# A change to a kernel

A Trainium2 kernel in raw Bass. Each change is traced through the code before it is run; then its result is given, and at the end why.

## The inputs

From the reference program:

~~~python
D_MODEL = 1024
BATCH = 1
SEQ = 256
DEPTH = 1
GRID_W = 64
CTX_LEN = 256
MLA_HEADS = 8
MLA_Q_RANK = 256
MLA_KV_RANK = 256
MLA_NOPE = 64
MLA_ROPE = 32
MLA_V = 64
MLA_SCALE = (MLA_NOPE + MLA_ROPE) ** -0.5
Q_BLOCK = 128
RET_HEADS = 4
RET_DK = 128
RET_DV = 128
RET_CHUNK = 128
D_FF = 2816
CONV_WIDTH = 3
ROPE_BASE = 10000.0
EPS = 1e-6
MLA_WIDTH = MLA_HEADS * MLA_V
RET_WIDTH = RET_HEADS * RET_DV
MIX_WIDTH = MLA_WIDTH + RET_WIDTH
IN_SIZES = (MLA_Q_RANK, MLA_KV_RANK, MLA_ROPE, RET_HEADS * RET_DK, RET_HEADS * RET_DK, RET_WIDTH, RET_WIDTH)
IN_SPLITS = tuple(int(v) for v in np.cumsum(IN_SIZES)[:-1])
IN_COLS = int(sum(IN_SIZES))
CHUNK = 64
D_MIX = D_MODEL
SWA_HEAD_DIM = 64
SWA_HEADS = (D_MIX // 2) // SWA_HEAD_DIM
SWA_KV_HEADS = 2
SWA_WIDTH = SWA_HEADS * SWA_HEAD_DIM
SWA_KV_WIDTH = SWA_KV_HEADS * SWA_HEAD_DIM
WINDOW = 128
WINDOW_CHUNKS = WINDOW // CHUNK
HGRN_HEAD_DIM = 128
HGRN_WIDTH = D_MIX - SWA_WIDTH
D_IN = sum(IN_SIZES_2)
MEM_LEN = 256
def setup_inputs(seed=0):
    out = dict(first_inputs(seed))
    for name, value in second_inputs(seed + 1).items():
        if name != "x":
            out[name + "_2"] = value
    return out
def setup_inputs(seed=0):
    import zlib
    import numpy as np
    out = dict(_drawn_inputs(seed))
    spreads = {}
    factors = {'g_norm1': 7.161,
     'g_q': 8.0,
     'g_kv': 8.0,
     'g_ret': 8.0,
     'g_norm2': 6.408,
     'conv_b': 6.005,
     'sinks_2': 64.0,
     'hgrn_lb_2': 5.966}
    for name, (base, spread) in spreads.items():
        noise = np.random.default_rng([zlib.crc32(name.encode()), seed]).standard_normal(out[name].shape)
        drawn = base * np.exp(spread * noise) if base else spread * noise
        out[name] = __import__('jax').numpy.asarray(drawn.astype(out[name].dtype))
    for name, factor in factors.items():
        out[name] = (out[name] * factor).astype(out[name].dtype)
    return out
~~~

## The kernel

This version passes the check below. Parts that the changes do not touch are left out, as marked.

~~~python
import math
from contextlib import ExitStack
import concourse.bass as bass
import numpy as np
from concourse import mybir
F32 = mybir.dt.float32
F32R = mybir.dt.float32r
U32 = mybir.dt.uint32
ALU = mybir.AluOpType
ACT = mybir.ActivationFunctionType
AX_X = mybir.AxisListType.X
P = 128
D = 1024
KD = D // P
T = 2
# ... lines 16 to 23 left out
RH, RD = 4, 128
# ... lines 25 to 33 left out
UNIT = 1024
NRAW = 6
NSPLIT = 3
C_ID = 0
C_SEL = C_ID + 128
C_ONES = C_SEL + 2
C_RCOS = C_ONES + 128
# ... lines 41 to 43 left out
C_WEXP = C_MSIN + T * ROPE
C_PF = C_WEXP + 4
C_PB = C_PF + 512
C_XF = C_PB + 512
C_XB = C_XF + 256
C_E1 = C_XB + 256
C_SWA = C_E1
# ... lines 51 to 53 left out
def constants():
# ... lines 55 to 71 left out
    row = np.arange(P)
# ... lines 73 to 81 left out
    for t in range(T):
# ... lines 83 to 85 left out
        at = C_SWA + t * P
# ... lines 87 to 91 left out
VEC = {}
VEC_GROUPS = (
# ... lines 94 to 102 left out
        VEC[_name] = (_g, _at, _n)
# ... lines 104 to 108 left out
def plan_panels(a):
    out = []
    def add(name, kind, matrix, c0, cols, kt=KD, nk=2):
        out.append((name, kind, kt, nk, cols, [(0, cols, matrix, c0)]))
    def ada(ps):
        for p in ps:
            add(f"ada{p}", "sum" if p in SUMMED else "ada", a["w_ada"], 512 * p, 512)
# ... lines 116 to 163 left out
for _name, _, _n in NORMS:
    SUMS_BEFORE[_name] = _sums
    _sums += T * _n
POWS = ["x1", "ctx", "cq", "mem", "ckv", "ckvc", "ret", "x2", "final", "hgrn",
        "mixpost", "xpre", "xpost", "ffnpre", "ffnpost"]
POW = {name: n for n, name in enumerate(POWS)}
POW_COLS = {"ret": 8, "hgrn": 8, "final": 4}
ROUNDS = ([("mla", t, h) for t in range(T) for h in range(MLA_H)]
          + [("swa", t, h) for t in range(T) for h in range(SWA_H)]
# ... lines 173 to 181 stand in the diff
MLA_PANELS = (6, 7, 8, 9)
FILLERS = {"mla": tuple(f"ada{p}" for p in MLA_PANELS), "swa": ("ih", "gh", "wv0"), "x": ()}
# ... lines 184 to 195 left out
def group_of(r):
    kind, t, h = r
    per = 2 if kind == "x" else 8
# ... lines 199 to 209 stand in the diff
    for name, n in START_ORDER:
        _, kind, kt, nk, cols, sources = by_name[name]
        add_unit(name, n * nk, nk, cols, sources, kind)
    started = {name for name, _ in START_ORDER}
    for name, kind, kt, nk, cols, sources in panels:
        if kind == "sum" or name in started:
            continue
        for n, k0 in enumerate(LATE_FIRST.get(name, range(0, kt, nk))):
            add_unit(name, k0, nk, cols, sources, kind)
            for _ in range(SUMS_BESIDE.get((name, n), 0)):
                add_unit(*sums.pop(0))
# ... lines 221 to 230 stand in the diff
    with ExitStack() as ctx:
        base = (nc.sbuf_base + 63) // 64 * 64
        at = [base]
        top = [0]
        def sb(name, shape, dt=F32):
            nbytes = (int(np.prod(shape[1:])) * 4 + 31) // 32 * 32
            t = nc.alloc_sbuf_tensor_at(name, shape, dt, offset=at[0])
            at[0] += nbytes
            top[0] = max(top[0], at[0])
            return t
        raw = [sb(f"raw{i}", [P, UNIT]) for i in range(NRAW)]
        w_hi = [sb(f"w_hi{i}", [P, UNIT], F32R) for i in range(NSPLIT)]
        w_lo = [sb(f"w_lo{i}", [P, UNIT], F32R) for i in range(NSPLIT)]
        res = sb("res", [P, T, D])
        row = sb("row", [P, T, D])
# ... lines 246 to 252 left out
        k0 = sb("k0", [P, C_RCOS])
# ... lines 254 to 278 left out
        at[0] = prob_at
        diag = sb("diag", [P, TOK])
        r2 = sb("r2", [P, TOK])
        at[0] = prob_at
        rstate = sb("rstate", [P, 2, 512])
        rtmp = sb("rtmp", [P, 2, 512])
        at[0] = epoch
        gate = sb("gate", [P, 2, D])
        c_parts_at = at[0]
        c_parts = sb("c_parts", [P, KD, P], F32R)
        at[0] = c_parts_at
        late_sum = sb("late_sum", [P, 2, 512])
        assert at[0] == c_parts_at + 4 * KD * P
        csilu = sb("csilu", [P, 2, KD])
        modrow = sb("modrow", [P, 2, 512])
        k1 = sb("k1", [P, C_E1 - C_RCOS])
        g_ret = sb("g_ret", [P, 512])
        lgam = sb("lgam", [P, 8])
# ... lines 297 to 304 left out
        vrow = [sb(f"vrow{g}", [P, P]) for g in range(len(VEC_GROUPS))]
        in_ctx = sb("in_ctx", [P, T, D])
        at[0] = shared
# ... lines 308 to 313 left out
        at[0] = after_hc
# ... lines 315 to 319 left out
        after_rows = at[0]
        at[0] = after_hc
# ... lines 322 to 324 left out
        assert at[0] <= after_rows
        at[0] = after_rows
        rv_row = sb("rv_row", [P, T, 512])
        sgate = sb("sgate", [P, T, 512])
# ... lines 329 to 334 stand in the diff
        xi_b = sb("xi_b", [P, RH, TOK])
        xi = (xi_f, xi_b)
        bn = sb("bn", [P, T, RH, 6])
        mv = sb("mv", [P, T, RH, 2])
        at[0] = h_at
        rqT = sb("rqT", [P, RH, TOK])
        rkT = sb("rkT", [P, RH, TOK])
        qT = sb("qT", [P, MLA_H, TOK])
        at[0] = epoch + 4 * (C_END - C_E1 + 3 * D)
# ... lines 344 to 350 left out
        at[0] = epoch
# ... lines 352 to 373 left out
        end = at[0]
        at[0] = qs_at
        sxqT = sb("sxqT", [P, KD, TOK])
        at[0] = qs_at
        mix_row = sb("mix_row", [P, T, D])
        at[0] = end
        Vx = sb("Vx", [P, T, D])
        assert at[0] >= ffn_end
        KxT = sb("KxT", [P, KD, TOK])
        assert top[0] <= nc.sbuf_usable_end, (top[0], nc.sbuf_usable_end)
        bank = [ctx.enter_context(nc.psum_tensor(f"bank{i}", [P, 512], F32)) for i in range(8)]
        def sem(name):
            return ctx.enter_context(nc.semaphore(name))
# ... lines 387 to 392 stand in the diff
        act_step = sem("act_step")
        dve_step = sem("dve_step")
        in_c = sem("in_c")
        in_vec = sem("in_vec")
        in_conv = sem("in_conv")
        in_ident = sem("in_ident")
        in_k1 = sem("in_k1")
        in_decay = sem("in_decay")
        in_mem = sem("in_mem")
        in_ctxx = sem("in_ctxx")
        in_x = sem("in_x")
# ... lines 404 to 409 left out
        csilu_ready = sem("csilu_ready")
        c_hi_ready = sem("c_hi_ready")
        c_lo_ready = sem("c_lo_ready")
# ... lines 413 to 423 left out
        wctx_ready = sem("wctx_ready")
        decay_ready = sem("decay_ready")
# ... lines 426 to 451 left out
        place, uses = {}, [0] * 8
# ... lines 453 to 458 left out
        def ps(name):
            return bank[place[name][0]]
        def free(ins, name):
            ins.then_inc(freed[place[name][0]], 1)
# ... lines 463 to 465 left out
        def multiplied(eng, i):
            group, _, last = group_of(ROUNDS[i])
# ... lines 468 to 471 left out
        vec_src = {}
# ... lines 473 to 481 left out
        def unit_view(t, u):
            _, _, nk, cols, _ = units[u]
            return t[:, 0:nk * cols]
# ... lines 485 to 489 left out
        def released(eng, u):
            if u in ends:
                ready(eng, ("end", units[u][0]))
            else:
                eng.wait_ge(w_used, inner[u])
# ... lines 495 to 540 left out
        def turn_gain(name, k):
# ... lines 542 to 545 left out
            gain = {"mem": "g_mem_2", "cq": "g_q", "ckv": "g_kv", "ckvc": "g_kv", "mix": "g_mix_pre_2",
                    "xpre": "g_x_pre_2", "ffnpre": "g_ffn_pre_2"}[name]
            return vec(gain, k), None
        NORM_ROWS = ["x1", "ctx", "cq", "mem", "ckv", "ckvc", "x2", "mix"]
        ROWS_BY_DVE = {name: sum(T if WIDTH.get(m, D) == 256 else 1 for m in NORM_ROWS[:n + 1])
                       for n, name in enumerate(NORM_ROWS)}
        ROWS_BY_ACT = {name: sum(WIDTH.get(m, D) == D for m in NORM_ROWS[:n + 1]) for n, name in enumerate(NORM_ROWS)}
        RES = {"wout": 4, "down": 8, "final": 10, "mixpost": 14, "xpost": 18, "ffnpost": 22}
        BEFORE = {"xpre": "mixpost", "ffnpre": "xpost"}
        def rows_scaled(eng, name):
# ... lines 556 to 562 stand in the diff
            def claim(name, b):
                if uses[b]:
                    pe.wait_ge(freed[b], uses[b])
                place[name] = (b, uses[b])
                uses[b] += 1
                return bank[b]
            def fill(ins, name):
                ins.then_inc(filled[place[name][0]], 1)
# ... lines 571 to 578 left out
            def three(o, xh, xl, yh, yl, first, last, skip=False):
                pe.matmul(o, xh, yh, start=first, stop=False, skip_group_check=skip)
                pe.matmul(o, xh, yl, start=False, stop=False, skip_group_check=skip)
                return pe.matmul(o, xl, yh, start=False, stop=last, skip_group_check=skip)
            def panel(name, outs, step, before=None):
                _, kind, kt, nk, cols, _ = next(x for x in panels if x[0] == name)
                place[("end", name)] = place[outs[-1]]
                for u in units_of[name]:
                    first_k = units[u][1]
# ... lines 588 to 594 stand in the diff
                    final = u == last_unit[name]
                    begin = u == first_unit[name]
                    for use in outs:
                        for kk in range(nk):
                            k = first_k + kk
                            ins = step(k, use, hi[:, kk, :], lo[:, kk, :], begin and kk == 0, final and kk == nk - 1)
                        if final:
                            fill(ins, use)
                    if not final:
                        ins.then_inc(w_used, 1)
                    yield
            def run(steps):
                for _ in steps:
                    pass
# ... lines 609 to 622 left out
                def step(k, use, hi, lo, first, last):
                    t = use[1]
                    if t >= T and ctx_before is not None:
                        ctx_before(k)
                    sh, sl = (xh, xl) if t < T else ctxT
                    s = slice((t % T) * P, (t % T + 1) * P)
                    return three(ps(use)[:, 0:hi.shape[1]], sh[:, k, s], sl[:, k, s], hi, lo, first, last)
# ... lines 630 to 639 left out
                def step(k, use, hi, lo, first, last):
                    for n in range(2):
                        c = (2 * use[1] + n) * P
                        o = ps(use)[:, n * TOK:(n + 1) * TOK]
                        f = first and n == 0
                        pe.matmul(o, hi[:, c:c + P], xh[:, k, :], start=f, stop=False, skip_group_check=True)
                        pe.matmul(o, hi[:, c:c + P], xl[:, k, :], start=False, stop=False, skip_group_check=True)
                        ins = pe.matmul(o, lo[:, c:c + P], xh[:, k, :], start=False, stop=last,
                                        skip_group_check=True)
                    return ins
                yield from panel(name, outs, step, before)
            def turn(name, wait_src=None, pairs=None, banks=None):
                src = turn_src(name)
                kt = next(x[1] for x in TURNS if x[0] == name)
                if name in UNSCALED:
                    pass
                elif wait_src is None:
                    rows_scaled(pe, name)
                else:
                    wait_src()
                for p in pairs or range(kt // 2):
                    use = ("turn", name, p)
                    o = claim(use, banks[p % 2] if banks else next_small())
                    if name in UNSCALED:
                        pe.wait_ge(res_ready, RES[BEFORE[name]] - 2 * T + T * (p // 2 + 1))
                    for kk in range(2):
                        for t in range(T):
                            c = (kk * T + t) * P
                            ins = pe.transpose(o[:, c:c + P], src(t, 2 * p + kk), ident)
                    fill(ins, use)
# ... lines 670 to 677 left out
            def turn_vectors(g, b=None):
                n = vcol[g].shape[1]
                o = claim(("vec", g), next_small() if b is None else b)
                if g == 0:
                    pe.wait_ge(in_c, 16 * 2)
                elif g == 1:
                    pe.wait_ge(in_vec, 16 * 10)
                else:
                    pe.wait_ge(in_conv, 16 * 4)
                fill(pe.transpose(o[:, 0:n], vrow[g][0:n, :], ident[0:n, 0:n]), ("vec", g))
            turn_vectors(0)
# ... lines 689 to 704 stand in the diff
                for j in range(4):
                    ins = pe.matmul(o[:, 2 * j:2 * j + 2], m[:, j * P:(j + 1) * P], ones[:, 0:2], start=True, stop=True)
                fill(ins, use)
            def ada_spread(p, b=None):
                emptied(pe, (f"ada{p}", 0))
                use = ("spread", p)
                o = claim(use, next_small() if b is None else b)
                m = modrow[:, ADA_ORDER.index(p) % 2, :]
                for j in range(4):
                    ins = pe.matmul(o[:, 2 * j:2 * j + 2], m[:, j * P:(j + 1) * P], sel_col, start=True, stop=True)
                fill(ins, use)
            def cq_steps():
                use = ("cq", 0)
                claim(use, 4)
                def step(k, use, hi, lo, first, last):
                    for t in range(T):
                        x = slice(t * P, (t + 1) * P)
                        ins = three(ps(use)[:, t * TOK:(t + 1) * TOK], hT_hi[:, k, x], hT_lo[:, k, x], hi, lo,
# ... lines 723 to 761 stand in the diff
            rv = rows_steps("rv", hT_hi, hT_lo, None, cT, b=0)
            next(rv)
            turn("mem")
            run(rv)
            rows_panel("rq", hT_hi, hT_lo, b=4)
            for name, b in (("cq", 6), ("ckv", 7), ("ckvc", 0)):
# ... lines 768 to 770 left out
            for what, src in (("rk", rk_row), ("rq", rq_row)):
# ... lines 772 to 849 left out
            def attend(kind, work=()):
                rounds = [r for r in ROUNDS if r[0] == kind]
                start = ROUND[rounds[0]]
                def score(r):
                    i = ROUND[r]
                    _, t, h = r
# ... lines 856 to 881 left out
                def times_values(r):
                    i = ROUND[r]
                    _, t, h = r
                    group, at_, last = group_of(r)
# ... lines 886 to 890 left out
                    nk = key_tiles(kind, t)
# ... lines 892 to 936 left out
            def ffn(up, down, pre, gen):
                if pre in UNSCALED:
                    turn(pre)
                first = cols_steps(f"{up}0", hT_hi, hT_lo, turn_before(pre))
# ... lines 941 to 976 left out
            def step(k, use, hi, lo, first, last):
                c = slice(use[1] * P, (use[1] + 1) * P)
                o = ps(use)[:, 0:TOK]
                pe.matmul(o, hi[:, c], hT_hi[:, k, :], start=first, stop=False)
                pe.matmul(o, hi[:, c], hT_lo[:, k, :], start=False, stop=False)
                return pe.matmul(o, lo[:, c], hT_hi[:, k, :], start=False, stop=last)
            run(panel("kva", [("kva", 1), ("kva", 0)], step))
            def swa_work():
# ... lines 985 to 1007 left out
                first, second = place[("ih", 0)][0], place[("gh", 0)][0]
# ... lines 1009 to 1103 left out
            def x_work():
# ... lines 1105 to 1108 left out
                next(wo0)
                yield
            wo0 = rows_steps("wo0", hT_hi, hT_lo, turn_before("xo"), b=2)
            attend("x", x_work())
            next(wo0)
            turn("xo", lambda: crossed(1), range(2, 4), (4, 5))
            run(wo0)
            rows_panel("wo1", hT_hi, hT_lo, b=0)
            side[0] = 1
            ffn("gu", "dn", "ffnpre", 1)
# ... lines 1119 to 1142 stand in the diff
                    sp.wait_ge(gate_zero, 1)
                    sp.dma_start(gate[0:1, 0, :], a["b_ada"][2 * D:3 * D].partition_broadcast(1)).then_inc(in_gate, 16)
                    sp.dma_start(gate[0:1, 1, :], a["b_ada"][5 * D:6 * D].partition_broadcast(1)).then_inc(in_gate, 16)
            for p in range(2):
                sp.wait_ge(res_ready, RES["ffnpost"] - 2 * T + T * p + 1)
                sp.dma_start(out[0, 0:P, 512 * p:512 * p + 512], res[:, 0, 512 * p:512 * p + 512]).then_inc(stored, 16)
            sp.wait_ge(stored, 16 * 2 * T)
# ... lines 1150 to 1155 stand in the diff
                w = POW_COLS.get(name, T)
                pool.wait_ge(var_ready, n + 1)
                pool.tensor_tensor(rstd[:, n, 0:w], var[:, n, 0:w], mhalf[:, 0:w], ALU.pow).then_inc(rstd_ready, 1)
        @block.scalar
        def _(act):
            steps = [0]
            def step(ins):
                steps[0] += 1
                ins.then_inc(act_step, 1)
            def settle():
                act.wait_ge(act_step, steps[0])
            fed = [0]
            def feed(name, held=0):
                feed_units(reach(last_unit[name] + 1 if name else 0, held))
            def feed_units(stop):
# ... lines 1171 to 1177 stand in the diff
                    if n >= NSPLIT:
                        released(act, split_units[n - NSPLIT])
                    act.activation(unit_view(w_hi[n % NSPLIT], u), unit_view(raw[u % NRAW], u),
# ... lines 1181 to 1197 stand in the diff
                    act.wait_ge(ssq_ready, squares[0])
                act.activation(junk[:, 0:src.shape[1]], src, ACT.Square,
                               accum_out=square_column(name, part, t)).then_inc(ssq_ready, 1)
                squares[0] += 1
            def scale_row(name, src, dst):
                act.wait_ge(rstd_ready, POW[name] + 1)
                act.activation(dst, src, ACT.Copy, scale=rstd[:, POW[name], 1:2]).then_inc(row_ready_act, 1)
            def turn(name, after=None, pairs=None):
                kt, scaled = next(x[1:3] for x in TURNS if x[0] == name)
                hi, _, c = turn_dst(name)
                limit = reach(last_unit[after] + 1, 1) if after else 0
                for p in pairs or range(kt // 2):
                    if p != 1:
                        feed_one(limit)
                    use = ("turn", name, p)
                    dst = hi[:, 2 * p:2 * p + 2, c:c + TOK]
                    if scaled:
                        emptied(act, use)
                        act.activation(dst, fbuf[:, p % 2, :, :], ACT.Copy).then_inc(turn_hi, 1)
                    else:
                        ready(act, use)
                        act.activation(dst, ps(use)[:, :].rearrange("p (k t) -> p k t", k=2),
                                       ACT.Copy).then_inc(turn_hi, 1)
# ... lines 1221 to 1226 stand in the diff
            act.wait_ge(csilu_ready, 2)
# ... lines 1228 to 1234 stand in the diff
                n = ADA_ORDER.index(p)
                if n >= 2:
# ... lines 1237 to 1266 stand in the diff
            feed("cq")
            use = ("cq", 0)
# ... lines 1269 to 1271 left out
            for t in range(T):
                square("cq", 0, t, cq_row[:, t, :])
            feed_one()
            act.wait_ge(in_decay, 16)
            step(act.activation(lgam[:, :], lgam[:, :], ACT.Exp))
# ... lines 1277 to 1279 left out
            act.wait_ge(in_k1, 16)
            for d in range(2):
                for h in range(RH):
                    act.activation(wctx[:, d, h, :], k1[:, C_WEXP - C_RCOS + 2 * d:C_WEXP - C_RCOS + 2 * d + 2],
                                   ACT.Exp, scale=lgam[:, 4 * d + h:4 * d + h + 1]).then_inc(wctx_ready, 1)
# ... lines 1285 to 1303 left out
            for t in range(2 * T):
                use = ("rv", t)
                ready(act, use)
                dst = rv_row if t < T else rvc_row
                free(act.activation(dst[:, t % T, :], ps(use)[:, :], ACT.Copy), use)
            for h in range(RH):
                act.wait_ge(decay_ready, h + 1)
                act.activation(decay[:, h, :, :], decay[:, h, :, :], ACT.Exp).then_inc(decay_exp_ready, 1)
            feed("rq")
            ready(act, ("end", "rv"))
            for h in range(RH):
                for d in range(2):
                    c = (C_XF, C_XB)[d] - C_RCOS
                    act.activation(xi[d][:, h, :], k1[:, c:c + TOK], ACT.Exp,
                                   scale=lgam[:, 4 * d + h:4 * d + h + 1]).then_inc(xi_ready, 1)
# ... lines 1319 to 1372 left out
            def attend(kind, events={}):
# ... lines 1374 to 1377 left out
                def exponentials(r):
                    i = ROUND[r]
                    _, t, h = r
# ... lines 1381 to 1461 left out
            act.activation(mix_row[:, 1, :], row[:, 1, :], ACT.Copy, scale=rs12[:, 1:2]).then_inc(row_ready_act, 1)
# ... lines 1463 to 1577 left out
            for p in range(2):
                act.wait_ge(res_ready, RES["ffnpost"] - 2 * T + T * p + 2)
                act.dma_start(out[0, P:2 * P, 512 * p:512 * p + 512],
                              res[:, 1, 512 * p:512 * p + 512]).then_inc(stored, 16)
        @block.vector
        def _(dve):
            steps = [0]
            def step(ins):
                steps[0] += 1
                ins.then_inc(dve_step, 1)
            def settle():
                dve.wait_ge(dve_step, steps[0])
            fed = [0]
            def feed(name, held=0):
                feed_units(reach(last_unit[name] + 1 if name else 0, held))
            def accumulate(u):
                name, k0, nk, cols, _ = units[u]
                chunk = int(name[3:])
                acc = sum_of(chunk)
                dve.wait_ge(raw_landed[u % NRAW], landed[u])
                for k in range(k0, k0 + nk):
# ... lines 1599 to 1605 left out
                    else:
# ... lines 1607 to 1609 left out
                        ins = dve.tensor_scalar(acc, w, csilu[:, 0, 0:1], None, ALU.mult)
                    if k < k0 + nk - 1:
                        step(ins)
                ins.then_inc(unit_ready, 1)
            def feed_units(stop):
                while fed[0] < min(stop, len(units)):
                    u = fed[0]
# ... lines 1617 to 1624 stand in the diff
                    dve.tensor_tensor(unit_view(w_lo[n % NSPLIT], u), unit_view(raw[u % NRAW], u),
                                      unit_view(w_hi[n % NSPLIT], u).bitcast(F32), ALU.subtract).then_inc(unit_ready, 1)
            def variance(name):
                c, w, parts = SUMS_BEFORE[name], WIDTH[name], PARTS[name]
                n = POW[name]
                dve.wait_ge(ssq_ready, c + T * parts)
                if parts == 1:
                    dve.tensor_scalar(var[:, n, 0:T], ssq[:, c:c + T], 1.0 / w, EPS, ALU.mult,
                                      ALU.add).then_inc(var_ready, 1)
                    return
                m = T * parts // 2
                step(dve.tensor_tensor(sums[:, 0:m], ssq[:, c:c + m], ssq[:, c + m:c + 2 * m], ALU.add))
                settle()
                ins = dve.tensor_scalar(var[:, n, 0:T], sums[:, 0:T], 1.0 / w, EPS, ALU.mult, ALU.add)
                if parts == 4:
                    step(ins)
                    settle()
                    step(dve.reciprocal(sums[:, 4:6], var[:, n, 0:T]))
                    settle()
                    step(dve.tensor_tensor(sums[:, 6:8], sums[:, 2:4], sums[:, 4:6], ALU.mult))
                    settle()
                    ins = dve.tensor_scalar(var[:, n, T:2 * T], sums[:, 6:8], 1.0 / w, EPS, ALU.mult, ALU.add)
                ins.then_inc(var_ready, 1)
            def scale_rows(name, srcs, dsts):
                dve.wait_ge(rstd_ready, POW[name] + 1)
                for t in range(len(srcs)):
                    dve.tensor_scalar(dsts[t], srcs[t], rstd[:, POW[name], t:t + 1], None, ALU.mult).then_inc(row_ready, 1)
            def turn(name, after=None, pairs=None, between=None):
                kt, scaled = next(x[1:3] for x in TURNS if x[0] == name)
                hi, lo, c = turn_dst(name)
# ... lines 1655 to 1681 left out
                for n, p in enumerate(ps_):
# ... lines 1683 to 1685 left out
                    if p in (1, 2):
                        feed_units(min(fed[0] + 1, limit))
                    if between is not None and n == 0:
                        between()
            def columns(g):
                ready(dve, ("vec", g))
                n = vcol[g].shape[1]
# ... lines 1693 to 1698 stand in the diff
                                  csilu[:, i, :].unsqueeze(2).broadcast_to([P, KD, 32]),
                                  c_parts[:, :, 64 * i:64 * i + 32].bitcast(F32), ALU.subtract).then_inc(c_lo_ready, 1)
            feed(None)
            def spread(p):
                use = ("spread", p)
                ready(dve, use)
                b = vec("b_ada")
                o = ps(use)[:, 0:8].rearrange("p (j c) -> p j c", c=2)
# ... lines 1707 to 1711 left out
            def gain_column(n, scale, g, uses, some=slice(0, KD)):
                for use in uses:
                    emptied(dve, use)
                settle()
                step(dve.scalar_tensor_tensor(acol[:, n, some], scale[:, some], 1.0, vec(g)[:, some], ALU.add,
                                              ALU.mult))
            def gains_of(p):
                some = slice(4 * p, 4 * p + 4)
# ... lines 1720 to 1748 stand in the diff
            emptied(dve, ("vec", 1))
            lb = vec("hgrn_lb_2")
            step(dve.tensor_tensor(lbc[:, 0, :], lb[:, 0:HH], lb[:, HH:2 * HH], ALU.max))
            settle()
# ... lines 1753 to 1773 left out
            def rope_ret(use, t, dst):
# ... lines 1775 to 1777 left out
                for i, c in enumerate((C_RCOS, C_RSIN)):
# ... lines 1779 to 1785 left out
                    tmp.append(rtmp[:, i, :].rearrange("p (h b d) -> p h b d", b=2, d=64))
                settle()
                emptied(dve, use)
                A, B = tmp
                o = dst[:, t, :].rearrange("p (h b d) -> p h b d", b=2, d=64)
                turn_pairs(o[:, :, 0, :], o[:, :, 1, :], A[:, :, 0, :], A[:, :, 1, :], B[:, :, 0, :],
                           B[:, :, 1, :]).then_inc(ret_row_ready, 1)
# ... lines 1793 to 1798 stand in the diff
            dve.wait_ge(in_k1, 16)
            for t in range(T):
                rope_ret(("rk", t), t, rk_row)
            feed_units(min(fed[0] + 1, reach(last_unit["ckvpe"] + 1)))
            dve.wait_ge(wctx_ready, 8)
            for t in range(T):
                use = ("rk", T + t)
                ready(dve, use)
                for d, dst in enumerate((rkf, rkb)):
# ... lines 1808 to 1819 left out
            for t in range(T):
                emptied(dve, ("ckvpe", t))
                step(rope_mla(kpe_row[:, t:t + 1, :], t, 1))
                settle()
            feed_units(fed[0] + 1)
# ... lines 1825 to 1827 left out
            settle()
            step(dve.reciprocal(lbc[:, 3, :], lbc[:, 3, :]))
            settle()
# ... lines 1831 to 1846 stand in the diff
                rope_ret(("rq", t), t, rq_row)
            for name in ("cq", "ckv", "ckvc"):
                feed_units(fed[0] + 1)
                turn(name)
            feed_units(min(reach(last_unit["rg"] + 1), last_unit["ukv1"] + 1))
# ... lines 1852 to 1855 left out
            dve.wait_ge(decay_exp_ready, RH)
            for h in range(RH):
                use = ("ratt", h)
                ready(dve, use)
                dst = decay[:, h, :, :].rearrange("p a b -> p (a b)")
                free(dve.scalar_tensor_tensor(dst, ps(use)[:, :], RET_SCALE, dst, ALU.mult, ALU.mult), use)
            feed_units(min(reach(last_unit["uq0"] + 1), last_unit["ukv1"] + 1))
            dve.wait_ge(xi_ready, 2 * RH)
# ... lines 1864 to 1900 left out
            for t in range(T):
                emptied(dve, ("ret", t))
                dve.tensor_tensor(row[:, t, 512:], row[:, t, 512:], sgate[:, t, :], ALU.mult).then_inc(ret_out_ready, 1)
# ... lines 1904 to 1923 left out
            def attend(kind, events={}):
# ... lines 1925 to 1927 left out
                def maxima(r):
                    i = ROUND[r]
                    _, t, h = r
# ... lines 1931 to 1976 left out
            def divide(r):
                kind, t, _ = r
                group, n, _ = group_of(r)
# ... lines 1980 to 2002 left out
            def gated(name, g):
                for p in range(2):
                    feed(f"{name}{p}", p)
                    for t in range(T):
# ... lines 2007 to 2012 left out
                        dve.tensor_tensor(res[:, t, c], res[:, t, c], o, ALU.add).then_inc(res_ready, 1)
                        if name == "down":
                            dve.wait_ge(res_ready, RES["down"] - 2 * T + T * p + t + 1)
                            dve.tensor_tensor(row[:, t, c], res[:, t, c], g_final[:, c], ALU.mult).then_inc(xg_ready, 1)
# ... lines 2017 to 2071 left out
            dve.tensor_scalar(mix_row[:, 0, :], row[:, 0, :], rs12[:, 0:1], None, ALU.mult).then_inc(row_ready, 1)
# ... lines 2073 to 2166 left out
            for t in range(T):
                emptied(dve, ("ho", t))
                dve.tensor_tensor(row[:, t, 512:], row[:, t, 512:], hg[:, t, :], ALU.mult).then_inc(hgrn_out_ready, 1)
            turn("o2", None, range(2, 4))
            def postnorm(name, panel_name, n):
# ... lines 2172 to 2184 left out
                for p in range(2):
                    c = slice(512 * p, 512 * p + 512)
                    for t in range(T):
                        emptied(dve, (f"{panel_name}{p}", t))
                        dve.scalar_tensor_tensor(res[:, t, c], row[:, t, c], rstd[:, POW[name], t:t + 1],
                                                 res[:, t, c], ALU.mult, ALU.add).then_inc(res_ready, 1)
# ... lines 2191 to 2253 left out
~~~

## The check

Each version is built for the chip and then run in the instruction-level simulator with its race detector on. The run must end, and the outputs must be finite and agree with the reference within bounds. A version can fail by a data race, a semaphore race, a deadlock, NaN or inf, wrong values, a read of memory that it has not written, or a refusal by the build. The simulator fills memory that was never written with NaN and refuses most reads of bytes that still belong to an earlier tile. The race detector takes semaphore waits and drains, with what follows from them, as order. Queue order serves between TensorE's matmuls and transposes, except in the row-tile case below; on another engine it does not order a compute instruction's write after an earlier compute instruction's read, whatever the distance. It also counts as data races, when nothing orders them, two engines on one PSUM bank and 32-partition quadrant, reads included; two matmuls from different row tiles of one tiling mode into one bank and quadrant; and two Pool instructions in which different Q7 cores both read or both write the same 16 partitions, the cores being counted from each operand's start partition. A wait on an engine's compute instruction covers its earlier compute instructions. Most reads of SBUF or PSUM bytes last written under another tensor's name are refused, padding included.

## Change 1, to the kernel above

~~~diff
--- before.py
+++ after.py
@@ -173,9 +173,9 @@
           + [("x", t, 2 * g + h) for g in range(XH // 2) for t in range(T) for h in range(2)])
 ROUND = {r: n for n, r in enumerate(ROUNDS)}
 ADA_ORDER = [0, 2, 1, 3]
-START_ORDER = ([("ada0", n) for n in range(4)] + [("ada2", n) for n in range(4)]
-               + [("cq", 0), ("ada1", 0), ("ada1", 1), ("ada1", 2), ("rk", 0), ("ada1", 3)]
-               + [("ada3", n) for n in range(4)] + [("rk", 1), ("cq", 1), ("rk", 2), ("rk", 3)])
+START_ORDER = ([(f"ada{p}", n) for p in ADA_ORDER for n in range(4)]
+               + [("cq", 0), ("rk", 0), ("rk", 1), ("cq", 1), ("rk", 2), ("rk", 3)])
+DIRECT = (("ada0", 0), ("ada0", 1), ("ada1", 0), ("ada3", 0))
 def key_tiles(kind, t):
     return {"mla": 4, "swa": t + 1, "x": 2}[kind]
 UNSCALED = ("xpre", "ffnpre")
@@ -199,11 +199,12 @@
     return (kind, t, h // per), h % per, h % per == per - 1
 def build(nc, a, const, out):
     panels = plan_panels(a)
-    units, units_of, summed = [], {name: [] for name, *_ in panels}, []
+    units, units_of, summed, direct = [], {name: [] for name, *_ in panels}, [], []
     def add_unit(name, k0, nk, cols, sources, kind):
         units_of[name].append(len(units))
         units.append((name, k0, nk, cols, sources))
         summed.append(kind == "sum")
+        direct.append((name, k0 // nk) in DIRECT)
     sums = [(name, k0, nk, cols, sources, kind) for p in SUMMED for name, kind, kt, nk, cols, sources in panels
             if name == f"ada{p}" for k0 in range(0, kt, nk)]
     by_name = {x[0]: x for x in panels}
@@ -221,10 +222,12 @@
     assert not sums
     last_unit = {name: us[-1] for name, us in units_of.items()}
     first_unit = {name: us[0] for name, us in units_of.items()}
-    split_units = [u for u in range(len(units)) if not summed[u]]
+    split_units = [u for u in range(len(units)) if not summed[u] and not direct[u]]
+    ready_count = np.cumsum([not d for d in direct]).tolist()
+    direct_count = np.cumsum(direct).tolist()
     split_of = {u: n for n, u in enumerate(split_units)}
     ends = set(last_unit.values())
-    inner = np.cumsum([u not in ends and not summed[u] for u in range(len(units))]).tolist()
+    inner = np.cumsum([u not in ends and not summed[u] and not direct[u] for u in range(len(units))]).tolist()
     def reach(u, held=0):
         n = sum(x < u for x in split_units) + NSPLIT - 1 - held
         return split_units[min(n, len(split_units) - 1)] + 1
@@ -329,6 +332,8 @@
         decay = sb("decay", [P, RH, T, TOK])
         after_ret = at[0]
         at[0] = after_rows
+        c_full = sb("c_full", [P, KD, P])
+        at[0] = after_rows
         kT = sb("kT", [P, MLA_H, 2 * TOK])
         assert at[0] <= after_ret
         at[0] = after_ret
@@ -387,6 +392,9 @@
         raw_landed = [sem(f"raw_landed{i}") for i in range(NRAW)]
         w_hi_ready = sem("w_hi_ready")
         unit_ready = sem("unit_ready")
+        direct_used = sem("direct_used")
+        c_full_zero = sem("c_full_zero")
+        c_full_ready = sem("c_full_ready")
         w_used = sem("w_used")
         filled = [sem(f"filled{i}") for i in range(8)]
         freed = [sem(f"freed{i}") for i in range(8)]
@@ -556,7 +564,10 @@
             eng.wait_ge(row_ready, ROWS_BY_DVE[name])
             if WIDTH.get(name, D) == D:
                 eng.wait_ge(row_ready_act, ROWS_BY_ACT[name])
-        landed = {}
+        landed, _count = {}, [0] * NRAW
+        for u, x in enumerate(units):
+            _count[u % NRAW] += 16 * len(x[4])
+            landed[u] = _count[u % NRAW]
         block = ctx.enter_context(nc.Block())
         @block.tensor
         def _(pe):
@@ -588,7 +599,7 @@
                     if before is not None:
                         for k in range(first_k, first_k + nk):
                             before(k)
-                    pe.wait_ge(unit_ready, u + 1)
+                    pe.wait_ge(unit_ready, ready_count[u])
                     slot = split_of[u] % NSPLIT
                     hi = unit_view(w_hi[slot], u).rearrange("p (k n) -> p k n", k=nk)
                     lo = unit_view(w_lo[slot], u).rearrange("p (k n) -> p k n", k=nk)
@@ -689,16 +700,39 @@
             def ada_steps(p, b):
                 name = f"ada{p}"
                 use = (name, 0)
-                claim(use, b)
-                def step(k, use, hi, lo, first, last):
-                    pe.matmul(ps(use)[:, :], c_parts[:, k, :], hi, start=first, stop=False)
-                    return pe.matmul(ps(use)[:, :], c_parts[:, k, :], lo, start=False, stop=last)
-                yield from panel(name, [use], step)
+                o = claim(use, b)
+                place[("end", name)] = place[use]
+                us = units_of[name]
+                for u in us:
+                    first_k, nk = units[u][1:3]
+                    if direct[u]:
+                        pe.wait_ge(c_full_ready, 2)
+                        pe.wait_ge(raw_landed[u % NRAW], landed[u])
+                        w = unit_view(raw[u % NRAW], u).rearrange("p (k n) -> p k n", k=nk)
+                        for kk in range(nk):
+                            k = first_k + kk
+                            ins = pe.matmul(o[:, :], c_full[:, k, :], w[:, kk, :], start=k == 0, stop=k == KD - 1)
+                        ins.then_inc(direct_used, 1)
+                    else:
+                        pe.wait_ge(c_lo_ready, 2)
+                        pe.wait_ge(unit_ready, ready_count[u])
+                        slot = split_of[u] % NSPLIT
+                        hi = unit_view(w_hi[slot], u).rearrange("p (k n) -> p k n", k=nk)
+                        lo = unit_view(w_lo[slot], u).rearrange("p (k n) -> p k n", k=nk)
+                        for kk in range(nk):
+                            k = first_k + kk
+                            pe.matmul(o[:, :], c_parts[:, k, :], hi[:, kk, :], start=k == 0, stop=False)
+                            ins = pe.matmul(o[:, :], c_parts[:, k, :], lo[:, kk, :], start=False, stop=k == KD - 1)
+                        if u == us[-1]:
+                            fill(ins, use)
+                        else:
+                            ins.then_inc(w_used, 1)
+                    yield
             def sum_spread(p, b=None):
                 use = ("spread", p)
                 o = claim(use, next_small() if b is None else b)
                 m = sum_of(p)
-                pe.wait_ge(unit_ready, last_unit[f"ada{p}"] + 1)
+                pe.wait_ge(unit_ready, ready_count[last_unit[f"ada{p}"]])
                 if p in (4, 5, 10, 11):
                     fill(pe.matmul(o[:, :], ones, m, start=True, stop=True), use)
                     return
@@ -723,39 +757,34 @@
                                     first and t == 0, last, True)
                     return ins
                 yield from panel("cq", [use], step, turn_before("x1"))
-            pe.wait_ge(c_lo_ready, 2)
             cT = (hcT_hi, hcT_lo)
-            ada0, ada2 = ada_steps(0, 0), ada_steps(2, 1)
+            ada0, ada2, ada1, ada3 = (ada_steps(p, n) for n, p in enumerate(ADA_ORDER))
             next(ada0)
-            turn_vectors(1)
+            next(ada0)
             run(ada0)
+            turn_vectors(1, 5)
             next(ada2)
             next(ada2)
             ada_spread(0, 5)
+            turn("x1", None, range(2), (6, 7))
             run(ada2)
-            turn("x1", None, range(2), (6, 7))
+            next(ada1)
             ada_spread(2, 5)
+            run(ada1)
+            next(ada3)
+            turn("ctx", None, range(2), (6, 7))
+            ada_spread(1, 5)
+            run(ada3)
+            turn("x1", None, range(2, 4), (6, 7))
             cq = cq_steps()
             next(cq)
-            ada1 = ada_steps(1, 5)
-            next(ada1)
-            next(ada1)
-            turn("ctx", None, range(2), (6, 7))
-            next(ada1)
+            ada_spread(3, 5)
             rk = rows_steps("rk", hT_hi, hT_lo, turn_before("x1"), cT, b=0, ctx_before=turn_before("ctx"))
             next(rk)
-            run(ada1)
-            ada3 = ada_steps(3, 6)
-            next(ada3)
-            next(ada3)
-            ada_spread(1, 7)
-            run(ada3)
-            turn("x1", None, range(2, 4), (7, 5))
-            ada_spread(3, 6)
+            turn("ctx", None, range(2, 4), (6, 7))
             next(rk)
-            turn("ctx", None, range(2, 4), (7, 5))
             for g in range(2, len(VEC_GROUPS)):
-                turn_vectors(g, 6)
+                turn_vectors(g, 5)
             run(cq)
             run(rk)
             rows_panel("ckvpe", hT_hi, hT_lo, None, cT, b=4)
@@ -1119,24 +1148,34 @@
         @block.sync
         def _(sp):
             count = [0] * NRAW
+            for t in range(T):
+                sp.dma_start(res[:, t, :], a["x"][t * P:(t + 1) * P, :]).then_inc(in_x, 16)
             for u, (name, k0, nk, cols, sources) in enumerate(units):
                 slot = u % NRAW
                 if u >= NRAW:
-                    sp.wait_ge(unit_ready, u - NRAW + 1)
+                    v = u - NRAW
+                    if direct[v]:
+                        sp.wait_ge(direct_used, direct_count[v])
+                    else:
+                        sp.wait_ge(unit_ready, ready_count[v])
                 dst = unit_view(raw[slot], u).rearrange("p (k n) -> p k n", k=nk)
                 for c0, width, matrix, m0 in sources:
                     src = matrix[k0 * P:(k0 + nk) * P, m0:m0 + width].rearrange("(k p) n -> p k n", p=P)
                     sp.dma_start(dst[:, :, c0:c0 + width], src).then_inc(raw_landed[slot], 16)
                     count[slot] += 16
-                landed[u] = count[slot]
+                assert landed[u] == count[slot]
                 if u == last_unit["ada2"]:
                     sp.dma_start(in_ctx[:, :, :], a["ctx"].rearrange("(t p) d -> p t d", p=P)).then_inc(in_ctxx, 16)
-                if u == first_unit["rk"]:
+                if u == last_unit["ada0"]:
+                    for name, _ in VEC_GROUPS[1]:
+                        g, r, n = VEC[name]
+                        sp.dma_start(vrow[g][r:r + n, :], vec_src[name]).then_inc(in_vec, 16)
+                if u == last_unit["ada1"]:
                     for group, done in ((2, in_conv), (3, in_conv)):
                         for name, _ in VEC_GROUPS[group]:
                             g, r, n = VEC[name]
                             sp.dma_start(vrow[g][r:r + n, :], vec_src[name]).then_inc(done, 16)
-                if u == last_unit["ada3"] + 1:
+                if u == units_of["rk"][1]:
                     sp.dma_start(lgam[:, :], a["ret_decay"].partition_broadcast(P)).then_inc(in_decay, 16)
                     sp.dma_start(k1[:, :], const[:, C_RCOS:C_E1]).then_inc(in_k1, 16)
                     sp.dma_start(g_ret[:, :], a["g_ret"].partition_broadcast(P)).then_inc(in_gains, 16)
@@ -1150,6 +1189,7 @@
         @block.gpsimd
         def _(pool):
             pool.memset(mhalf[:, :], -0.5).then_inc(mhalf_ready, 1)
+            pool.memset(c_full[:, :, :], 0.0).then_inc(c_full_zero, 1)
             pool.memset(gate[:, :, :], 0.0).then_inc(gate_zero, 1)
             pool.wait_ge(mhalf_ready, 1)
             for n, name in enumerate(POWS):
@@ -1171,7 +1211,7 @@
                 while fed[0] < min(stop, len(units)):
                     u = fed[0]
                     fed[0] += 1
-                    if summed[u]:
+                    if summed[u] or direct[u]:
                         continue
                     n = split_of[u]
                     act.wait_ge(raw_landed[u % NRAW], landed[u])
@@ -1181,17 +1221,13 @@
                                    ACT.Copy).then_inc(w_hi_ready, 1)
             def feed_one(stop=None):
                 n = fed[0]
-                while summed[n]:
+                while summed[n] or direct[n]:
                     n += 1
                 feed_units(n + 1 if stop is None else min(n + 1, stop))
             for name, _ in VEC_GROUPS[0]:
                 g, r, n = VEC[name]
                 act.dma_start(vrow[g][r:r + n, :], vec_src[name]).then_inc(in_c, 16)
             act.dma_start(k0[:, :], const[:, 0:C_RCOS]).then_inc(in_ident, 16)
-            for name, _ in VEC_GROUPS[1]:
-                g, r, n = VEC[name]
-                act.dma_start(vrow[g][r:r + n, :], vec_src[name]).then_inc(in_vec, 16)
-            act.dma_start(res[:, :, :], a["x"].rearrange("(t p) d -> p t d", p=P)).then_inc(in_x, 16)
             squares = [0]
             def square(name, part, t, src):
                 if squares[0]:
@@ -1221,6 +1257,8 @@
             def halves_of(use, dst):
                 ready(act, use)
                 free(act.activation(dst, ps(use)[:, :].rearrange("p (k t) -> p k t", k=2), ACT.Copy), use)
+            act.wait_ge(in_x, 16 * T)
+            square("x1", 0, 0, res[:, 0, :])
             emptied(act, ("vec", 0))
             act.activation(csilu[:, 0, :], vec("c"), ACT.Silu).then_inc(csilu_ready, 1)
             act.activation(csilu[:, 1, :], vec("c_ctx"), ACT.Silu).then_inc(csilu_ready, 1)
@@ -1228,7 +1266,7 @@
             for i in range(2):
                 act.activation(c_parts[:, :, 64 * i:64 * i + 32],
                                csilu[:, i, :].unsqueeze(2).broadcast_to([P, KD, 32]), ACT.Copy).then_inc(c_hi_ready, 1)
-            feed(None)
+            square("x1", 0, 1, res[:, 1, :])
             def ada(p):
                 use = (f"ada{p}", 0)
                 ready(act, use)
@@ -1237,30 +1275,27 @@
                     ready(act, ("spread", ADA_ORDER[n - 2]))
                 free(act.activation(modrow[:, n % 2, :], ps(use)[:, :], ACT.Copy), use)
             feed_units(4)
-            act.wait_ge(in_x, 16)
-            square("x1", 0, 0, res[:, 0, :])
-            feed_units(5)
-            square("x1", 0, 1, res[:, 1, :])
+            scale_row("x1", res[:, 1, :], row[:, 1, :])
             feed_units(6)
             ada(0)
             feed_units(8)
-            scale_row("x1", res[:, 1, :], row[:, 1, :])
+            act.wait_ge(in_ctxx, 16)
+            square("ctx", 0, 0, in_ctx[:, 0, :])
             feed_units(10)
             ada(2)
+            square("ctx", 0, 1, in_ctx[:, 1, :])
+            feed_units(11)
             turn("x1", None, range(2))
-            feed_units(11)
-            act.wait_ge(in_ctxx, 16)
-            square("ctx", 0, 0, in_ctx[:, 0, :])
-            square("ctx", 0, 1, in_ctx[:, 1, :])
             feed_units(12)
             scale_row("ctx", in_ctx[:, 1, :], in_ctx[:, 1, :])
+            feed_units(14)
+            ada(1)
             turn("ctx", None, range(2))
-            feed_units(16)
-            ada(1)
-            feed("ada3")
+            feed_units(17)
             ada(3)
+            feed_units(18)
             turn("x1", None, range(2, 4))
-            feed_one()
+            feed_units(19)
             turn("ctx", None, range(2, 4))
             ready(act, ("turn", "x1", 3))
             act.dma_start(row[:, :, :], a["mem_2"].rearrange("(t p) d -> p t d", p=P)).then_inc(in_mem, 16)
@@ -1617,8 +1652,10 @@
                     fed[0] += 1
                     if summed[u]:
                         if units[u][1]:
-                            dve.wait_ge(unit_ready, u)
+                            dve.wait_ge(unit_ready, ready_count[u] - 1)
                         accumulate(u)
+                        continue
+                    if direct[u]:
                         continue
                     n = split_of[u]
                     dve.wait_ge(w_hi_ready, n + 1)
@@ -1693,6 +1730,10 @@
                 free(dve.tensor_copy(vcol[g][:, :], ps(("vec", g))[:, 0:n]), ("vec", g))
             columns(0)
             emptied(dve, ("vec", 0))
+            dve.wait_ge(csilu_ready, 2)
+            dve.wait_ge(c_full_zero, 1)
+            for i in range(2):
+                dve.tensor_copy(c_full[:, :, 64 * i:64 * i + 1], csilu[:, i, :].unsqueeze(2)).then_inc(c_full_ready, 1)
             dve.wait_ge(c_hi_ready, 2)
             for i in range(2):
                 dve.tensor_tensor(c_parts[:, :, 64 * i + 32:64 * i + 64],
@@ -1720,29 +1761,30 @@
                 gain_column(0, modc[:, 8:16], "g_norm1", [("spread", p), ("spread", 2 + p)], some)
                 gain_column(2, modx[:, 8:16], "g_norm1", [], some)
                 settle()
+            feed_units(4)
+            variance("x1")
+            feed_units(5)
+            scale_rows("x1", [res[:, 0, :]], [row[:, 0, :]])
             columns(1)
-            feed_units(5)
-            variance("x1")
-            feed_units(7)
+            feed_units(6)
             spread(0)
             feed_units(8)
-            scale_rows("x1", [res[:, 0, :]], [row[:, 0, :]])
-            feed_units(9)
             spread(2)
             gains_of(0)
-            turn("x1", None, range(2))
+            turn("x1", None, range(2), lambda: feed_units(10))
             feed_units(11)
             variance("ctx")
             scale_rows("ctx", [in_ctx[:, 0, :]], [in_ctx[:, 0, :]])
             feed_units(12)
-            turn("ctx", None, range(2), lambda: feed_units(13))
-            feed_units(16)
             spread(1)
-            feed("ada3")
+            feed_units(14)
+            turn("ctx", None, range(2), lambda: feed_units(15))
+            feed_units(17)
             spread(3)
             gains_of(1)
+            feed_units(18)
             turn("x1", None, range(2, 4))
-            feed_units(fed[0] + 1)
+            feed_units(19)
             turn("ctx", None, range(2, 4))
             for g in range(2, len(VEC_GROUPS)):
                 columns(g)
@@ -1793,6 +1835,17 @@
                 dve.wait_ge(ret_row_ready, rope_count[0] + 1)
                 rope_count[0] += 1
             rope_count = [0]
+            feed_units(fed[0] + 1)
+            dve.wait_ge(in_k1, 16)
+            dve.wait_ge(wctx_ready, 8)
+            for h in range(RH):
+                dst = decay[:, h, :, :].rearrange("p a b -> p (a b)")
+                step(dve.tensor_scalar(dst, k1[:, C_PF - C_RCOS:C_PB - C_RCOS], lgam[:, h:h + 1], None, ALU.mult))
+            settle()
+            for h in range(RH):
+                dst = decay[:, h, :, :].rearrange("p a b -> p (a b)")
+                dve.scalar_tensor_tensor(dst, k1[:, C_PB - C_RCOS:C_XF - C_RCOS], lgam[:, RH + h:RH + h + 1], dst,
+                                         ALU.mult, ALU.add).then_inc(decay_ready, 1)
             variance("cq")
             scale_rows("cq", [cq_row[:, t, :] for t in range(T)], [cq_row[:, t, :] for t in range(T)])
             feed("rk")
@@ -1831,16 +1884,6 @@
             step(dve.tensor_tensor(lbc[:, 4, :], lbc[:, 1, :], lbc[:, 3, :], ALU.mult))
             settle()
             step(dve.tensor_scalar(lbc[:, 5, :], lbc[:, 4, :], -1.0, 1.0, ALU.mult, ALU.add))
-            dve.wait_ge(in_k1, 16)
-            dve.wait_ge(wctx_ready, 8)
-            for h in range(RH):
-                dst = decay[:, h, :, :].rearrange("p a b -> p (a b)")
-                step(dve.tensor_scalar(dst, k1[:, C_PF - C_RCOS:C_PB - C_RCOS], lgam[:, h:h + 1], None, ALU.mult))
-            settle()
-            for h in range(RH):
-                dst = decay[:, h, :, :].rearrange("p a b -> p (a b)")
-                dve.scalar_tensor_tensor(dst, k1[:, C_PB - C_RCOS:C_XF - C_RCOS], lgam[:, RH + h:RH + h + 1], dst,
-                                         ALU.mult, ALU.add).then_inc(decay_ready, 1)
             feed("rv")
             feed("rq")
             for t in range(T):
~~~

### Trace

1. The hunks, in order.
- START_ORDER becomes ada0, ada2, ada1, ada3 (four units each), then cq0, rk0, rk1, cq1, rk2, rk3. DIRECT names (ada0,0), (ada0,1), (ada1,0), (ada3,0).
- `direct`, `ready_count` and `direct_count` are new; `split_units` and `inner` drop direct units.
- `c_full` [P, KD, P] F32 is placed at `after_rows`.
- Semaphores `direct_used`, `c_full_zero`, `c_full_ready` are new; `landed` is computed up front.
- PE: `panel` waits on `ready_count[u]`; `ada_steps` is rewritten with a direct branch; the schedule is reordered over banks 0-3 (ada), 5 (spread, vec) and 6/7 (turns).
- SP: x is loaded in two DMAs; the slot wait splits by `direct`; group 1 vectors move here from ACT.
- Pool: memset of `c_full`.
- ACT: skips direct units; the opening is reordered; `feed(None)` is removed.
- DVE: two copies into `c_full`; direct units are skipped; the opening is reordered; the `decay` products move earlier.

2. Unit numbers. ada0 is 0-3, ada2 4-7, ada1 8-11, ada3 12-15, cq0 16, rk0 17, rk1 18, cq1 19, rk2 20, rk3 21. Direct units are 0, 1, 8, 12. `ada_steps` treats panels 0-3 as split panels, and kind "sum" belongs to the SUMMED panels that `sum_spread` serves, so `split_units` begins [2, 3, 4, 5, 6, 7, 9, 10, 11, 13, ...]. `ready_count` is 0, 0, 1, 2, 3 for units 0 to 4. `direct_count` is 1 at unit 0, 2 at unit 1, 3 at unit 8, 4 at unit 12.

3. Raw slots. Unit 6 reuses slot 0 and waits `direct_used` 1; unit 7 waits 2; unit 8 waits `unit_ready` 1, the subtract of unit 2; unit 14 waits `direct_used` 3; unit 18 waits 4. PE increments `direct_used` on the last matmul of each direct unit, in that order. `landed[u]` adds 16 per source per slot, as the SP loop does, and the assertion checks it. Each slot has one load in flight, so a wait cannot be met by a later load. This holds.

4. `w_used`. Is the PE consumption order the unit order? `next(ada0)` twice takes 0 and 1, `run` takes 2 and 3, then 4-7, 8-11, 12-15, cq 16, rk 17, rk 18, `run(cq)` 19, `run(rk)` 20 and 21. It is. No panel's last unit is direct, so `fill` still fires for each ada panel.

5. `c_full`. Pool zeroes it, DVE waits `c_full_zero` 1 and `csilu_ready` 2, then writes columns 0 and 64, and PE waits `c_full_ready` 2. All writes are under its own name and both matmul operands are F32. It takes 8*128*4 = 4096 bytes at `after_rows`, the bytes of `rv_row`. ACT writes `rv_row` only after `ready(act, use)` for rv, which PE fills long after its last direct matmul. The rows that `sel_col` picks are in left-out lines; rows 0 and 64 carry full c, and rows 32 and 96 of the direct share are zero.

6. `in_x` and `in_vec`. ACT waits `16 * T` = 32 for the two x loads, the full count the Trainium skill's DMA page asks for before data may be taken as landed. `in_vec` still totals 160. Vector group 1 goes through bank 5, and `ada_spread(0, 5)` claims that bank only after DVE's `columns(1)` has freed it, which also orders the column copy before `spread(0)`.

7. The engines' openings, run together. ACT, in program order: x landed, `square("x1", 0, 0, ...)`, `emptied(act, ("vec", 0))`, two Silu, two c_parts writes, `square("x1", 0, 1, ...)`, `feed_units(4)`, `scale_row("x1", res[:, 1, :], row[:, 1, :])`, `feed_units(6)`, `ada(0)`. `feed_units(4)` takes units 0 to 3, skips 0 and 1, and raises `w_hi_ready` to 2. Then `scale_row` holds ACT at `act.wait_ge(rstd_ready, POW[name] + 1)`, that is 1.

8. Who raises `rstd_ready` to 1? Pool, after `pool.wait_ge(var_ready, n + 1)` with n = 0. `var_ready` 1 comes from DVE's `variance("x1")`.

9. Does DVE reach `variance("x1")`? DVE runs `columns(0)`, the two `c_full` copies, the c_parts subtractions, and then the line `feed(None)`, which stands just before `def spread(p)`. The hunk at 1693 ends inside the subtraction statement and the next begins at 1720, so that line remains. Only ACT's `feed(None)` went. After it come the new `feed_units(4)` and `variance("x1")`.

10. The value of `feed(None)` on DVE. It calls `feed_units(reach(0, 0))`. In `reach`, n = 0 + 3 - 1 - 0 = 2, and `split_units[2] + 1` = 4 + 1 = 5. In the old version `split_units[2]` was 2 and both engines fed to 3. Now DVE feeds units 0 to 4: 0 and 1 are skipped, unit 2 waits `w_hi_ready` 1, unit 3 waits 2, unit 4 waits `n + 1` = 3.

11. Can `w_hi_ready` reach 3? Only `feed_units` on ACT raises it. The third increment is unit 4, in ACT's `feed_units(6)`, which follows `scale_row`. So DVE waits for ACT's unit 4, ACT waits for `rstd_ready` 1, Pool waits for `var_ready` 1, and DVE must pass `feed(None)` to give it. Might the old ACT `feed(None)` have covered unit 4? It is deleted and a `square` stands in its place.

12. Does another path break the cycle? PE uses units 0 to 3 and then stalls at unit 4 or earlier. SP can load further raw slots, but no load raises `w_hi_ready`, `var_ready` or `rstd_ready`. The Trainium skill's PSUM page gives ScalarE, VectorE and GpSimdE queues as strict FIFO, so ACT cannot pass its blocked `scale_row`. DVE's later `feed_units(4)` and `feed_units(5)` find `fed` already at 5, and come too late to matter.

13. The rest, briefly. The moved `decay` products wait `in_k1` 16 and `wctx_ready` 8. ACT gives the latter after `feed("cq")` and the lgam work, and SP loads k1 at rk's second unit. That place lies beyond the stall.

14. Forecast. Handshakes, slots and `c_full` ordering close. The opening does not: DVE's surviving `feed(None)` now reaches unit 4, whose high half ACT makes only after a row scale that needs DVE's next instruction. The cycle is independent of timing and comes before any output is stored, so the run should stop in a deadlock.

Verdict before the run: it deadlocks (chance of passing: 4 in 100).

### Result

The version deadlocked.

~~~text
DeadlockException: Deadlock detected!
simulate(): machine quiescent with 38 timeline(s) still parked — deadlock:
  core 0 I-200: parked on SemWait { wait: SyncWait { sync_type: semaphore, id: 107, ant_name: Some("unit_ready"), wait_mode: sem_ge_imm, wait_value: Some(3), wait_reg: None }, receive_overhead_ns: 29 }
  core 0 I-6106: parked on SemWait { wait: SyncWait { sync_type: semaphore, id: 107, ant_name: Some("unit_ready"), wait_mode: sem_ge_imm, wait_value: Some(3), wait_reg: None }, receive_overhead_ns: 0 }
  core 0 I-6747: parked on SemWait { wait: SyncWait { sync_type: semaphore, id: 153, ant_name: Some("var_ready"), wait_mode: sem_ge_imm, wait_value: Some(1), wait_reg: None }, receive_overhead_ns: 35 }
[cut]
~~~

## Trying a fix

Steps 9 to 11 found it: `unit_ready` 3 needs unit 4, `var_ready` 1 needs `variance("x1")`, both behind DVE's `feed(None)`. Delete that line. A like slip may follow: `wctx_ready` follows ACT's `feed_one()`, which needs unit 20 used; DVE's new `feed_units(fed[0] + 1)` stops at 19 unless left-out lines before it feed further.

~~~diff
--- before.py
+++ after.py
@@ -1740,5 +1740,4 @@
                                   csilu[:, i, :].unsqueeze(2).broadcast_to([P, KD, 32]),
                                   c_parts[:, :, 64 * i:64 * i + 32].bitcast(F32), ALU.subtract).then_inc(c_lo_ready, 1)
-            feed(None)
             def spread(p):
                 use = ("spread", p)
@@ -1836,5 +1835,5 @@
                 rope_count[0] += 1
             rope_count = [0]
-            feed_units(fed[0] + 1)
+            feed("cq")
             dve.wait_ge(in_k1, 16)
             dve.wait_ge(wctx_ready, 8)
~~~

DVE now splits units 2 and 3, gives `variance("x1")`, then meets unit 4 after ACT's `scale_row` is free. Before `wctx_ready`, `feed("cq")` matches ACT's own call, whose units need only earlier PE work, and its reach takes in unit 20. The left-out part of DVE's `turn` must fill both `fbuf` halves before `between` runs, as the old order needed. Aliasing of `c_full` or the earlier `decay` with left-out tensors remains a risk. Chance of passing: 77 in 100.

The patched version passed the check.

The run confirms that with both edits, DVE's `feed(None)` deleted and `feed("cq")` put in, the version ends with agreeing outputs; the patched version was not run on a chip. The patch cures the fault, and `c_full` and the direct units stay. The `feed("cq")` edit is a guess at left-out lines: no run showed that second slip or tested either edit alone, and it may put splitting ahead of `decay` needlessly. Making ACT's `feed_units(4)` into `feed_units(5)` would also break the first cycle, since ACT would then make unit 4's high half before its row scale; it does not touch the second suspected slip.

## Why change 1 failed

The rule that decides it comes from the code: `dve.wait_ge(w_hi_ready, n + 1)` can be met only by ACT's `feed_units`.

In the kernel before the change `split_units[2]` was 2, ACT also ran `feed(None)`, and its later feeds up to `feed_units(8)` preceded the row scale.

A chip would hang too: the waits are unsatisfiable, and the PSUM page makes the ScalarE, VectorE and GpSimdE queues strict FIFO.

The trace in hindsight. Steps 9 to 11 decided it, and they hold. Recounting gives the same: `ready_count` is 0, 0, 1, 2, 3 for units 0 to 4, the slot waits of step 3 hold, and `c_full` takes 4096 bytes.

Step 13 names the waits of the moved `decay` products but does not ask whether DVE has split unit 20 by then, so the words of step 14 that the handshakes close say more than was traced. Step 2 rests on the left-out SUMMED list, and step 5 leaves the `sel_col` rows open. The failing run stops too early to settle the `c_full` results; the patched version keeps that scheme and passes the check.

To carry over. When a change drops items from a list that a look-ahead bound indexes, recompute that bound at each remaining caller, and check that the producing engine emits the newly reached item before any wait that depends on the caller's next instructions.
